# A change to a kernel

A Trainium2 kernel in Tile. Each change is traced through the code before it is run; then its result is given, and at the end why.

## The inputs

From the reference program:

~~~python
D_MODEL = 1024
BATCH = 1
SEQ = 512
DEPTH = 2
GLA_HEADS = 4
GLA_DK = D_MODEL // 2 // GLA_HEADS
GLA_DV = D_MODEL // GLA_HEADS
GLA_GATE_RANK = 16
GLA_TAU = 16.0
GLA_CHUNK = 64
NSA_HEADS = 16
NSA_GROUPS = 4
NSA_HPG = NSA_HEADS // NSA_GROUPS
NSA_HEAD_DIM = D_MODEL // NSA_HEADS
CMP_BLOCK = 32
CMP_STRIDE = 16
CMP_HIDDEN = 256
SLC_BLOCK = 64
SLC_TOP_N = 16
WINDOW = 512
Q_BLOCK = 128
ROPE_THETA = 500000.0
ROT_DIM = NSA_HEAD_DIM // 4
N_EXPERTS = 16
N_EXPERT_GROUPS = 4
EXPERTS_PER_GROUP = N_EXPERTS // N_EXPERT_GROUPS
TOP_K = 2
D_FF_EXPERT = D_MODEL // 4
DN_ALPHA = (2 * DEPTH) ** 0.25
DN_BETA = (8 * DEPTH) ** -0.25
LN_EPS = 1e-5
NEG = -1e30
BIG = 1e30
N_GLA_LAYERS = (DEPTH + 1) // 2
N_NSA_LAYERS = DEPTH // 2
GLA_IN = 2 * GLA_HEADS * GLA_DK + 2 * GLA_HEADS * GLA_DV + GLA_GATE_RANK
NSA_IN = NSA_HEADS * NSA_HEAD_DIM + 6 * NSA_GROUPS * NSA_HEAD_DIM + 3 * NSA_HEADS
kernel_name = 'hybrid_gla_nsa_moe_deepnorm'
_drawn_inputs = setup_inputs
def setup_inputs(seed: int = 0) -> dict:
    key = jax.random.key(seed)
    ks = jax.random.split(key, 20)
    f32 = jnp.float32
    def nrm(k, shape, scale):
        return jax.random.normal(k, shape, f32) * scale
    D = D_MODEL
    nG, nN = N_GLA_LAYERS, N_NSA_LAYERS
    cmp_in = CMP_BLOCK * NSA_HEAD_DIM
    return {
        'x': nrm(ks[0], (BATCH, SEQ, D), 1.0),
        'gla_w_in': nrm(ks[1], (nG, D, GLA_IN), D ** -0.5),
        'gla_w_gate_up': nrm(ks[2], (nG, GLA_GATE_RANK, GLA_HEADS * GLA_DK), GLA_GATE_RANK ** -0.5),
        'gla_b_gate': nrm(ks[3], (nG, GLA_HEADS * GLA_DK), 0.1),
        'gla_norm_g': 1.0 + nrm(ks[4], (nG, GLA_DV), 0.02),
        'gla_w_out': nrm(ks[5], (nG, GLA_HEADS * GLA_DV, D), DN_BETA * (GLA_HEADS * GLA_DV) ** -0.5),
        'nsa_w_in': nrm(ks[6], (nN, D, NSA_IN), D ** -0.5),
        'nsa_w_cmp_k1': nrm(ks[7], (nN, cmp_in, CMP_HIDDEN), cmp_in ** -0.5),
        'nsa_w_cmp_k2': nrm(ks[8], (nN, CMP_HIDDEN, NSA_HEAD_DIM), CMP_HIDDEN ** -0.5),
        'nsa_w_cmp_v1': nrm(ks[9], (nN, cmp_in, CMP_HIDDEN), cmp_in ** -0.5),
        'nsa_w_cmp_v2': nrm(ks[10], (nN, CMP_HIDDEN, NSA_HEAD_DIM), CMP_HIDDEN ** -0.5),
        'nsa_cmp_pe': nrm(ks[11], (nN, CMP_BLOCK, NSA_HEAD_DIM), 0.1),
        'nsa_w_out': nrm(ks[12], (nN, NSA_HEADS * NSA_HEAD_DIM, D), DN_BETA * (NSA_HEADS * NSA_HEAD_DIM) ** -0.5),
        'moe_w_router': nrm(ks[13], (D, N_EXPERTS), D ** -0.5),
        'moe_b_router': nrm(ks[14], (N_EXPERTS,), 0.01),
        'moe_w_gate': nrm(ks[15], (DEPTH, N_EXPERTS, D, D_FF_EXPERT), D ** -0.5),
        'moe_w_up': nrm(ks[16], (DEPTH, N_EXPERTS, D, D_FF_EXPERT), D ** -0.5),
        'moe_w_down': nrm(ks[17], (DEPTH, N_EXPERTS, D_FF_EXPERT, D), DN_BETA * D_FF_EXPERT ** -0.5),
        'ln_g': 1.0 + nrm(ks[18], (DEPTH, 2, D), 0.02),
        'ln_b': nrm(ks[19], (DEPTH, 2, D), 0.02),
    }
def setup_inputs(seed=0):
    import zlib
    import numpy as np
    out = dict(_drawn_inputs(seed))
    spreads = {}
    factors = {'gla_norm_g': 4.232, 'nsa_cmp_pe': 5.331}
    for name, (base, spread) in spreads.items():
        noise = np.random.default_rng([zlib.crc32(name.encode()), seed]).standard_normal(out[name].shape)
        drawn = base * np.exp(spread * noise) if base else spread * noise
        out[name] = __import__('jax').numpy.asarray(drawn.astype(out[name].dtype))
    for name, factor in factors.items():
        out[name] = (out[name] * factor).astype(out[name].dtype)
    return out
~~~

## The kernel

This version passes the check below. Parts that the changes do not touch are left out, as marked.

~~~python
import math
from contextlib import ExitStack, contextmanager
import concourse.bass as bass
import concourse.tile as tile
from concourse import mybir
from concourse._compat import with_exitstack
from concourse.masks import make_identity
F32 = mybir.dt.float32
F16 = mybir.dt.float16
BF16 = mybir.dt.bfloat16
I32 = mybir.dt.int32
U8 = mybir.dt.uint8
AF = mybir.ActivationFunctionType
OP = mybir.AluOpType
AX = mybir.AxisListType
P = 128
D = 1024
KT = 8
NT = 4
S = 512
WS = 64.0
IWS = 1.0 / WS
ALPHA = 4 ** 0.25
EPS = 1e-5
NE = 16
CAP = 96
# ... lines 27 to 33 stand in the diff
NHL = 4
HS = 16.0
NEG = -1e30
class Trunk:
    def __init__(self, ctx, tc, a, out):
        self.ctx, self.tc, self.nc, self.a, self.out = ctx, tc, tc.nc, a, out
        pool = lambda name, bufs, **kw: ctx.enter_context(tc.tile_pool(name=name, bufs=bufs, **kw))
        self.cst = pool("cst", 1)
        self.wp = pool("wp", 1)
        self.xp = pool("xp", 1)
        self.ps = pool("ps", 8, space=bass.MemoryType.PSUM)
        self.dr = pool("dr", 1, space=bass.MemoryType.DRAM)
        self.ph, self.big, self.na2 = None, None, 0
        self.wx, self.nwx, self.unit = None, 0, 0
        self.queue = []
        self.consts()
    @contextmanager
    def phase(self, name, na2=0):
        old = self.ph, self.big, self.na2
        with self.tc.tile_pool(name=name, bufs=1, reuse_waits="tile") as p:
            self.ph = p
            if na2:
                self.big, self.na2 = p, na2
            yield
        self.ph, self.big, self.na2 = old
    def later(self, *fns):
        self.queue.extend(fns)
    def pump(self, n=None):
        n = len(self.queue) if n is None else min(n, len(self.queue))
        for _ in range(n):
            self.queue.pop(0)()
    def drain(self):
        while self.queue:
            self.pump()
    def const(self, shape, dt, name):
        return self.cst.tile(shape, dt, name=name, tag=name)
    def bank(self, dt=F32):
        return self.ps.tile([P, 512] if dt == F32 else [P, 1024], dt, name="bank", tag="bank")
    def xtile(self, name):
        return self.xp.tile([P, D], F32, name=name, tag="x", bufs=5)
    def A2(self, name="A2"):
        return self.big.tile([P, D], F32, name=name, tag="A2", bufs=self.na2)
    def xt_tile(self, name="xt"):
        return self.xp.tile([P, 2, KT, P], F16, name=name, tag="T", bufs=5)
    def tmp(self, shape, dt, tag, bufs=2):
        return self.ph.tile(shape, dt, name=tag, tag=tag, bufs=bufs)
# ... lines 80 to 93 left out
    def bcast(self, name, row, n, pool=None, tag=None):
        t = (pool or self.cst).tile([P, n], F32, name=tag or name, tag=tag or name)
        self.nc.sync.dma_start(t, bass.AP(tensor=row.tensor, offset=row.offset, ap=[[0, P], [1, n]]))
        return t
    def ln_params(self, i):
        r = []
        for n in ("lng", "lnb"):
            row = self.a[n][i:i + 1]
            t = self.ph.tile([P, D], F32, name=n, tag="ln", bufs=2)
# ... lines 103 to 122 stand in the diff
        hl = self.const([P, 2, n], F16, name)
        nc.scalar.activation(hl[:, 0], src, AF.Copy, scale=scale)
        nc.vector.scalar_tensor_tensor(hl[:, 1], src, scale, hl[:, 0], op0=OP.mult, op1=OP.subtract)
        return hl
    def hilo(self, hi, lo, src):
        self.nc.scalar.activation(hi, src, AF.Copy)
        self.nc.vector.tensor_sub(lo, src, hi)
# ... lines 130 to 138 left out
        ps = self.bank()
# ... lines 140 to 145 left out
    def proj_moving(self, out, w, xt):
        nc = self.nc
        for k in range(KT):
            s = slice(k * 256, (k + 1) * 256)
            nc.tensor.matmul(out, xt[0][:, k], w[0][:, s], start=(k == 0), stop=False)
            nc.tensor.matmul(out, xt[0][:, k], w[1][:, s], start=False, stop=False)
            nc.tensor.matmul(out, xt[1][:, k], w[0][:, s], start=False, stop=(k == KT - 1))
    def load_x(self):
        nc, a = self.nc, self.a
        xT = [self.ph.tile([P, KT, S], F16, name=f"xT{i}", tag="xT", bufs=2) for i in range(2)]
        for k in range(0, KT, 2):
            st = self.wp.tile([P, 2048], F32, name="wst", tag="wst", bufs=NST)
# ... lines 158 to 166 left out
    def transpose_split(self, src, name):
        nc = self.nc
        xt = self.xt_tile(name)
        for half in range(2):
            ps = self.bank()
            for j in range(4):
                k = half * 4 + j
                nc.tensor.transpose(ps[:, j * P:(j + 1) * P], src[:, k * P:(k + 1) * P], self.identf)
            v = ps.rearrange("p (k t) -> p k t", k=4)
            self.hilo(xt[:, 0, half * 4:half * 4 + 4], xt[:, 1, half * 4:half * 4 + 4], v)
        return [xt[:, 0], xt[:, 1]]
    def rsqrt(self, v, n, name):
        nc = self.nc
        t = self.tmp([P, 3, n], F32, "rsq" + name, 2)
        y, u = t[:, 0], t[:, 1]
        nc.vector.tensor_scalar(u.bitcast(I32), v.bitcast(I32), 1, None, op0=OP.logical_shift_right)
        nc.vector.tensor_scalar(y.bitcast(I32), u.bitcast(I32), -1.0, float(0x5F3759DF), op0=OP.mult, op1=OP.add)
        for _ in range(3):
            nc.vector.scalar_tensor_tensor(u, y, -0.5, y, op0=OP.mult, op1=OP.mult)
# ... lines 186 to 224 stand in the diff
        xt = self.xT[t] = self.transpose_split(self.x[t], f"xt{t}")
        o = self.bank()[:, :NE]
        for k in range(KT):
            s = slice(k * NE, (k + 1) * NE)
# ... lines 229 to 235 stand in the diff
        W = a["gla_in"]
        wl = self.split_small(sm["gl"], KT * 16, "wl")
        wgu = self.const([16, 512], F32, "wgu")
        nc.sync.dma_start(wgu, a["gla_gu"])
        ps = self.bank()
        for k in range(KT):
            s = slice(k * 16, (k + 1) * 16)
            nc.tensor.matmul(ps[:16], wl[:, 0, s], xT[0][:, k, :], start=(k == 0), stop=False)
            nc.tensor.matmul(ps[:16], wl[:, 0, s], xT[1][:, k, :], start=False, stop=False)
            nc.tensor.matmul(ps[:16], wl[:, 1, s], xT[0][:, k, :], start=False, stop=(k == KT - 1))
# ... lines 246 to 287 left out
        q2, k2T, dec, PT = [None] * 4, [None] * 4, [], [None] * 4
# ... lines 289 to 363 left out
    def gla_out(self, q2, k2T, dec, PT, v, gr):
        nc = self.nc
        st = [None] * 4
        def heads(p):
# ... lines 368 to 371 left out
            for h in range(4):
                hs = slice(h * 256, (h + 1) * 256)
# ... lines 374 to 395 left out
            for h in range(4):
                hs = slice(h * 256, (h + 1) * 256)
# ... lines 398 to 411 left out
    def moe_consts(self):
        nc = self.nc
        ws = self.small["wr"]
# ... lines 415 to 430 left out
        self.before = self.const([P, P], F16, "before")
        nc.vector.tensor_scalar(self.before, jp, 0.0, None, op0=OP.is_gt)
        self.yslots = self.dr.tile([SLOTS, D], F32, name="yslots")
# ... lines 434 to 436 left out
    def route(self):
        nc = self.nc
        T = lambda shape, name, dt=F32: self.tmp(shape, dt, "rt_" + name, 1)
        V = nc.vector
        s = self.rs
        V.tensor_scalar(s, s, 0.5, 0.5, op0=OP.mult, op1=OP.add)
# ... lines 443 to 453 left out
        V.tensor_tensor(t2, t2, t3, op=OP.max)
# ... lines 455 to 469 left out
        V.tensor_scalar(pen, ing1, 1.0, 1e30, op0=OP.subtract, op1=OP.mult)
# ... lines 471 to 474 left out
        oh = T([P, 2, NT, NE], "oh")
        first_max(mb, self.erank, NE, oh[:, 0], "a")
        V.scalar_tensor_tensor(mb, oh[:, 0], -2e30, mb, op0=OP.mult, op1=OP.add)
        first_max(mb, self.erank, NE, oh[:, 1], "b")
        o16 = T([P, NT, NE], "o16", F16)
        V.tensor_add(o16, oh[:, 0], oh[:, 1])
        pp = self.bank()
        for t in range(NT):
            for u in range(t + 1):
                nc.tensor.matmul(pp[:, t * NE:(t + 1) * NE], self.before if u == t else self.ones, o16[:, u],
                                 start=(u == 0), stop=(u == t))
        pc = pp[:, NT * NE:(NT + 1) * NE]
        for u in range(NT):
            nc.tensor.matmul(pc, self.ones, o16[:, u], start=(u == 0), stop=(u == NT - 1))
# ... lines 489 to 495 stand in the diff
        o2 = oh.rearrange("p c t e -> p c (t e)")
        V.tensor_mul(pr, o2, ov.rearrange("p t e -> p (t e)")[:, None, :].to_broadcast([P, 2, NT * NE]))
        sl = self.tmp([P, 2 * NT], F32, "rt_sl", 1)
        V.tensor_reduce(sl, pr.rearrange("p c (t e) -> p (c t) e", e=NE), axis=AX.X, op=OP.add)
        gi = self.tmp([P, 2 * NT], I32, "rt_gi", 2)
        V.tensor_scalar(gi, sl, float(SLOTS - 1), None, op0=OP.min)
        cm = self.tmp([P, 1], F32, "rt_cm", 1)
        V.tensor_reduce(cm, pc, axis=AX.X, op=OP.max)
        ci = self.tmp([P, 1], I32, "rt_ci", 2)
        V.tensor_copy(ci, cm)
        V.tensor_mul(pr, o2, s.rearrange("p t e -> p (t e)")[:, None, :].to_broadcast([P, 2, NT * NE]))
        gw = self.tmp([P, 2, NT], F32, "rt_gw", 2)
        V.tensor_reduce(gw.rearrange("p c t -> p (c t)"), pr.rearrange("p c (t e) -> p (c t) e", e=NE),
                        axis=AX.X, op=OP.add)
        sm = T([P, NT], "sm")
        V.tensor_add(sm, gw[:, 0], gw[:, 1])
        V.reciprocal(sm, sm)
        V.tensor_mul(gw, gw, sm[:, None, :].to_broadcast([P, 2, NT]))
        V.tensor_scalar(gw, gw, 1.0 / ALPHA, None, op0=OP.mult)
        gm = self.tmp([P, NT, NE], F32, "rt_gm", 2)
        V.tensor_mul(gm, oh[:, 0], gw[:, 0][:, :, None].to_broadcast([P, NT, NE]))
# ... lines 517 to 535 stand in the diff
            oh = self.tmp([P, NT, CAP], F16, "ohe", 3)
            for t in range(NT):
                nc.gpsimd.tensor_scalar(oh[:, t], self.icap, px[:, t, e:e + 1], None, op0=OP.is_equal)
            xh = self.tmp([P, 2, KT, CAP], F16, "xh", 2)
            for half in range(2):
                ps = self.bank()
                for j in range(4):
                    k = half * 4 + j
                    o = ps[:, j * CAP:(j + 1) * CAP]
                    for t in range(NT):
                        for i in range(2):
                            nc.tensor.matmul(o, xs[t][:, i, k * P:(k + 1) * P], oh[:, t], start=(t == 0 and i == 0),
# ... lines 548 to 560 stand in the diff
                    o = hp[:, (2 * i + fb) * CAP:(2 * i + fb + 1) * CAP]
                    for k in range(KT):
                        s = slice(k * 256 + fb * P, k * 256 + fb * P + P)
                        nc.tensor.matmul(o, w[0][:, s], xh[:, 0, k], start=(k == 0), stop=False)
                        nc.tensor.matmul(o, w[1][:, s], xh[:, 0, k], start=False, stop=False)
                        nc.tensor.matmul(o, w[0][:, s], xh[:, 1, k], start=False, stop=(k == KT - 1))
            sg = self.tmp([P, 2 * CAP], F32, "sg", 2)
            nc.scalar.activation(sg, hp[:, :2 * CAP], AF.Silu, scale=IWS)
            h = self.tmp([P, 2 * CAP], F32, "h", 2)
            nc.vector.scalar_tensor_tensor(h, hp[:, 2 * CAP:4 * CAP], HS * IWS, sg, op0=OP.mult, op1=OP.mult)
            hh = self.tmp([P, 2, 2, CAP], F16, "hh", 2)
            h3 = h.rearrange("p (f c) -> p f c", f=2)
# ... lines 573 to 578 stand in the diff
                for fb in range(2):
                    s = slice(fb * D + n * 512, fb * D + n * 512 + 512)
# ... lines 581 to 620 stand in the diff
                    ps = []
                    for w in (wg, wu):
                        b = self.bank()
                        for t in range(NT):
                            o = b[:, t * P:(t + 1) * P]
                            for k in range(KT):
                                s = slice(k * 256 + fb * P, k * 256 + fb * P + P)
                                nc.tensor.matmul(o, w[0][:, s], xT[t][0][:, k], start=(k == 0), stop=False)
                                nc.tensor.matmul(o, w[1][:, s], xT[t][0][:, k], start=False, stop=False)
                                nc.tensor.matmul(o, w[0][:, s], xT[t][1][:, k], start=False, stop=(k == KT - 1))
                        ps.append(b)
                    sg = self.A2("dsg")
                    nc.scalar.activation(sg[:, :S], ps[0], AF.Silu, scale=IWS)
                    nc.vector.scalar_tensor_tensor(sg[:, S:], ps[1], HS * IWS, sg[:, :S], op0=OP.mult, op1=OP.mult)
                    self.hilo(hh[:, 0, fb], hh[:, 1, fb], sg[:, S:])
                for t in range(NT):
                    ts = slice(t * P, (t + 1) * P)
                    for n in range(2):
                        py = self.bank()
                        for fb in range(2):
                            s = slice(fb * D + n * 512, fb * D + n * 512 + 512)
# ... lines 642 to 648 stand in the diff
        T = lambda shape, name, dt=BF16: self.tmp(shape, dt, name, 1)
        self.identb = T([P, P], "identb")
        nc.vector.tensor_copy(self.identb, self.identf)
# ... lines 652 to 677 left out
        nc.vector.tensor_add(x2, x2, w)
    def k_layout(self, kt, kf):
        nc = self.nc
# ... lines 681 to 700 stand in the diff
        rc = sm["rc"].rearrange("p (t d) -> p t d", t=NT)
        rs = sm["rs"].rearrange("p (t d) -> p t d", t=NT)
        ngw = self.split_small(sm["ng"], KT * 48, "ngs")
        kcA, kcB, vc = PT([P, P], "kcA"), PT([P, P], "kcB"), PT([P, 129], "vc")
        kA = [PT([P, 4, S], f"kA{b}") for b in range(2)]
        kB = [PT([P, 4, S], f"kB{b}") for b in range(2)]
        V = [[PT([P, 4, 129], f"V{b}{t}") for t in range(NT)] for b in range(2)]
        qA = [PT([P, NT, 4, P], f"qA{g}") for g in range(4)]
# ... lines 709 to 715 stand in the diff
            for t in range(NT):
                o = gb[:, t * 48:(t + 1) * 48]
                for k in range(KT):
                    s = slice(k * 48, (k + 1) * 48)
                    nc.tensor.matmul(o, xt[t][0][:, k], ngw[:, 0, s], start=(k == 0), stop=False)
                    nc.tensor.matmul(o, xt[t][0][:, k], ngw[:, 1, s], start=False, stop=False)
                    nc.tensor.matmul(o, xt[t][1][:, k], ngw[:, 0, s], start=False, stop=(k == KT - 1))
            g1 = gate.rearrange("p t h b -> p (t h b)")
            nc.scalar.activation(g1, gb[:, :NT * 48], AF.Tanh, scale=0.5 * IWS)
# ... lines 725 to 730 stand in the diff
                nc.scalar.activation(cf[:, :, 1], src, AF.Copy, scale=IWS)
                def post(j):
                    pt = self.bank()
                    for g in range(4):
                        nc.tensor.transpose(pt[:, g * P:(g + 1) * P], cf[:, j * 4 + g].rearrange("p a d -> p (a d)"),
                                            self.identf)
                    t = tp * 2 + j
                    for par in range(2):
                        r = slice(par * 64, par * 64 + 64)
                        sv = pt[r].rearrange("p (g c o e) -> p g c o e", g=4, o=8, e=2)[:, :, :, :, par]
                        dv = lambda i: pl[kind][r, i, :, 0:128].rearrange(
                            "p o (g c) -> p g c o", g=4)[:, :, t * 8:t * 8 + 8]
                        for g in range(4):
                            nc.scalar.copy(dv(0)[:, g], sv[:, g])
                            nc.vector.tensor_sub(dv(1)[:, g], sv[:, g], dv(0)[:, g])
# ... lines 746 to 748 left out
        def compress(kind, b, w):
            p = pl[kind]
            if b == 0:
                pe = sm["pe"].rearrange("p (s o) -> p o s", s=2)
                nc.scalar.copy(p[:, 0, :, 128:130], pe)
                nc.vector.tensor_sub(p[:, 1, :, 128:130], pe, p[:, 0, :, 128:130])
                hm[kind] = T([P, 2, 2, P], "hm" + kind), self.split_small(sm["w2" + kind], 128, "w2" + kind)
            h, w2 = hm[kind]
            o = self.bank()[:, :129]
            for j in range(16):
                ws = slice(j * P, (j + 1) * P)
                rhs = [p[:, i, j % 8, j // 8:j // 8 + 129] for i in range(2)]
                nc.tensor.matmul(o, w[0][:, ws], rhs[0], start=(j == 0), stop=False)
                nc.tensor.matmul(o, w[0][:, ws], rhs[1], start=False, stop=False)
                nc.tensor.matmul(o, w[1][:, ws], rhs[0], start=False, stop=(j == 15))
            bias = T([P, 1], "cb", F32, 2)
            nc.vector.tensor_scalar(bias, o[:, 128:129], IWS, None, op0=OP.mult)
            hx = T([P, 2, P], "hx", F32, 2)
            nc.vector.tensor_scalar(hx[:, 0], o[:, 0:128], IWS, bias, op0=OP.mult, op1=OP.add)
            nc.scalar.activation(hx[:, 1], hx[:, 0], AF.Tanh, scale=0.5)
            nc.vector.scalar_tensor_tensor(hx[:, 0], hx[:, 1], 1.0, hx[:, 0], op0=OP.add, op1=OP.mult)
            self.hilo(h[:, b, 0], h[:, b, 1], hx[:, 0])
            if b == 1:
                self.later(lambda: compress2(kind))
        def compress2(kind):
            h, w2 = hm[kind]
            po = self.bank()[:, :64]
            for b in range(2):
                ws = slice(b * 64, (b + 1) * 64)
# ... lines 778 to 792 left out
            def post():
                pt = self.bank(F16)
                nc.tensor.transpose(pt[:, 0:128], kt[:, 0:128], self.ident)
# ... lines 796 to 801 stand in the diff
            def evac(tp, ps):
                kf = T([P, 2, 4, 64], "kf", F32, 2)
                nc.scalar.activation(flat(kf), flat(ps), AF.Copy, scale=IWS)
                self.rope(kf, bc(rc, tp), bc(rs, tp), [P, 2, 4, 8])
                kt = PE([P, 8, 198], "kt")
# ... lines 807 to 809 left out
                def post(i, n):
                    pt = self.bank(F16)
                    for jh in range(8):
                        nc.tensor.transpose(pt[:n, jh * P:(jh + 1) * P], kt[:, jh, i * 128:i * 128 + n], self.ident)
                    dst = (kA, kB)[i][b][:n, :, tp * 256:(tp + 1) * 256].rearrange("p g (j k) -> p g j k", j=2)
                    src = pt[:n].rearrange("p (j g k) -> p g j k", j=2, g=4)
                    if i == 0:
                        nc.scalar.copy(dst, src)
                    else:
                        nc.vector.tensor_copy(dst, src)
# ... lines 820 to 831 left out
        def evac_q(g):
            def evac(tp, ps):
# ... lines 834 to 836 left out
                nc.scalar.activation(flat(qf), flat(ps), AF.Copy, scale=IWS / 8)
                self.rope(qf, bc(rc, tp), bc(rs, tp), [P, 2, 4, 8])
                for j in range(2):
                    qt = QT[g][:, tp * 2 + j]
                    nc.scalar.copy(qt[:, :, 64:128], qf[:, j])
                    nc.vector.tensor_sub(qt[:, :, 0:64], qf[:, j], qt[:, :, 64:128])
                def post():
                    pt = self.bank(F16)
                    for j in range(2):
                        for h in range(4):
                            nc.tensor.transpose(pt[:, (j * 4 + h) * P:(j * 4 + h + 1) * P],
# ... lines 848 to 854 stand in the diff
            mm = T([P, 3, NT, 4], "mm", F32, 2)
            def cmp():
                mc = self.bank()
# ... lines 858 to 861 left out
                        c = (t * 4 + h) * 32
                        nc.tensor.matmul(mc[:, c:c + 32], qA[g][:, t, h], kcA[:, g * 32:(g + 1) * 32], start=False,
                                         stop=(t == 3 and h == 3), skip_group_check=True)
# ... lines 865 to 874 stand in the diff
                        nc.tensor.matmul(o, qA[g][:, t, h0 + i], kA[b][:, g, :n], start=True, stop=False)
                        nc.tensor.matmul(o[:, n - P:], self.identb, self.mq, start=False, stop=True)
                    nc.vector.tensor_reduce(mm[:, b, t, h0:h0 + hb], sc[:, :hb * n].rearrange("p (h n) -> p h n", h=hb),
                                            axis=AX.X, op=OP.max)
            def fin():
                mt = QT[g][:, :, :, 128:134].rearrange("p t h (b e) -> p b t h e", b=3)
                nc.vector.tensor_scalar(mt[:, :, :, :, 0], mm, -1.0, None, op0=OP.mult)
                nc.vector.scalar_tensor_tensor(mt[:, :, :, :, 1], mm, -1.0, mt[:, :, :, :, 0], op0=OP.mult,
                                               op1=OP.subtract)
            def post(tp):
                pt = self.bank(F16)
                for j in range(2):
                    for h in range(4):
                        c = (j * 4 + h) * P
                        nc.tensor.transpose(pt[:70, c:c + P], QT[g][:, tp * 2 + j, h, 64:134], self.ident)
                nc.scalar.copy(qB[g][:70, tp * 2:tp * 2 + 2].rearrange("p t q -> p (t q)"), pt[:70])
# ... lines 891 to 900 stand in the diff
            for j in range(2):
# ... lines 902 to 921 stand in the diff
        return kcA, kcB, vc, kA, kB, V, qA, qB, gate
    def nsa_attn(self, T, kcA, kcB, vc, kA, kB, V, qA, qB, gate):
        nc = self.nc
# ... lines 925 to 927 left out
        def split(hi, lo, src, diag):
# ... lines 929 to 935 left out
        def cmp_scores(t):
# ... lines 937 to 939 left out
            for g in range(4):
                gs = slice(g * 32, (g + 1) * 32)
# ... lines 942 to 950 left out
        def scores(t, g, b):
            ph = self.wp.tile([P, 4, 2, S], F16, name="ph", tag="wst", bufs=NST)
            for j in range(t, -1, -1):
                st = self.bank()
# ... lines 955 to 965 left out
        def pv(t, g, b, ph):
            ob = self.bank()
            for h in range(4):
                hs = slice(h * P, (h + 1) * P)
# ... lines 970 to 975 left out
        def cmp_pv(g, pch):
            gs = slice(g * 32, (g + 1) * 32)
            ob = self.bank()
            for h in range(4):
                hs = slice(h * P, (h + 1) * P)
# ... lines 981 to 1000 left out
        order = [(t, g, b) for t in (3, 2, 1, 0) for g in range(4) for b in range(2)]
# ... lines 1002 to 1030 left out
def trunk_kernel(ctx: ExitStack, tc: tile.TileContext, a, out, stage=99):
# ... lines 1032 to 1035 left out
    for layer in range(2):
        if layer == 0:
            with m.phase("gla", 8):
                with m.phase("glap"):
                    g = m.gla(m.load_x())
                with m.phase("glao"):
                    m.out_proj_begin([m.load_unit(a["gla_out"][u]) for u in range(4)], *m.ln_params(0))
                    m.gla_out(*g)
        else:
# ... lines 1045 to 1055 stand in the diff
def layout(inputs):
    import numpy as np
    f = {k: np.ascontiguousarray(np.asarray(v)) for k, v in inputs.items()}
# ... lines 1059 to 1063 left out
    gw = f["gla_w_in"][0]
    nw = f["nsa_w_in"][0]
    x = f["x"][0]
    half = 8
# ... lines 1068 to 1082 left out
    wg, wu, wd = f["moe_w_gate"], f["moe_w_up"], f["moe_w_down"]
# ... lines 1084 to 1106 left out
~~~

## The check

Each version is built for the chip and then run in the instruction-level simulator with its race detector on. The run must end, and the outputs must be finite and agree with the reference within bounds. A version can fail by a data race, a semaphore race, a deadlock, NaN or inf, wrong values, a read of memory that it has not written, or a refusal by the build. The simulator fills memory that was never written with NaN and refuses most reads of bytes that still belong to an earlier tile. Tile gives a tile its slot at its first write; tiles of one tag take their slots in the order in which the code first writes them, while other ready work may be reordered; a deadlock over slots is found when the kernel is built.

## Change 1, to the kernel above

~~~diff
--- before.py
+++ after.py
@@ -27,7 +27,8 @@
 SLOTS = NE * CAP
 GTOP = 16.0
 NWX = 3
-PUMP = 4
+PUMP = 5
+NSA_FIRST = (4, 6, 8, 0)
 WCH = 2
 NB = 12
 NST = 3
@@ -103,20 +104,25 @@
             self.nc.sync.dma_start(t, bass.AP(tensor=row.tensor, offset=row.offset, ap=[[0, P], [1, D]]))
             r.append(t)
         return r
-    def load_unit(self, src):
-        nc = self.nc
+    def load_unit(self, src, after=(), wx=None):
+        nc, tc = self.nc, self.tc
         i = self.unit
         self.unit += 1
         st = self.wp.tile([P, 2048], F32, name="wst", tag="wst", bufs=NST)
         nc.sync.dma_start(st, src)
-        if self.wx is not None and i % (NHL + self.nwx) >= NHL:
+        if wx is None:
+            wx = self.wx is not None and i % (NHL + self.nwx) >= NHL
+        if wx:
             hl = self.wx.tile([P, 2, 2048], F16, name="whx", tag="whx", bufs=self.nwx)
         else:
             hl = self.wp.tile([P, 2, 2048], F16, name="whl", tag="whl", bufs=NHL)
-        for c in range(WCH):
-            s = slice(c * 2048 // WCH, (c + 1) * 2048 // WCH)
-            nc.scalar.activation(hl[:, 0, s], st[:, s], AF.Copy, scale=WS)
-            nc.vector.scalar_tensor_tensor(hl[:, 1, s], st[:, s], WS, hl[:, 0, s], op0=OP.mult, op1=OP.subtract)
+        with ExitStack() as order:
+            for ins in after:
+                order.enter_context(tc.issue_after(ins.ins))
+            for c in range(WCH):
+                s = slice(c * 2048 // WCH, (c + 1) * 2048 // WCH)
+                nc.scalar.activation(hl[:, 0, s], st[:, s], AF.Copy, scale=WS)
+                nc.vector.scalar_tensor_tensor(hl[:, 1, s], st[:, s], WS, hl[:, 0, s], op0=OP.mult, op1=OP.subtract)
         return hl[:, 0], hl[:, 1]
     def split_small(self, src, n, name, scale=WS):
         nc = self.nc
@@ -186,39 +192,45 @@
             nc.vector.tensor_mul(u, u, v)
             nc.vector.scalar_tensor_tensor(y, u, 1.5, y, op0=OP.add, op1=OP.mult)
         return y
-    def layer_norm(self, r, sums, lng, lnb, t):
-        nc = self.nc
+    def ln_stats(self, r, half):
+        if half == 0:
+            self.bn = self.tmp([P, 2, 6], F32, "bn", 4)
+        self.nc.vector.bn_stats(self.bn[:, half], r[:, half * 512:half * 512 + 512])
+    def layer_norm(self, r, lng, lnb):
+        nc = self.nc
+        V = nc.vector
         st = self.tmp([P, 6], F32, "lnst", 4)
-        if len(sums) == 2:
-            nc.vector.tensor_scalar(st[:, 0:1], sums[0], sums[1], -1.0 / D, op0=OP.add, op1=OP.mult)
-        else:
-            nc.vector.tensor_scalar(st[:, 0:1], sums[0], -1.0 / D, None, op0=OP.mult)
-        junk = self.tmp([P, D], F16, "junk", 1)
-        nc.scalar.activation(junk, r, AF.Square, bias=st[:, 0:1], accum_out=st[:, 1:2])
-        nc.vector.tensor_scalar(st[:, 2:3], st[:, 1:2], 1.0 / D, EPS / (ALPHA * ALPHA), op0=OP.mult, op1=OP.add)
-        y = self.rsqrt(st[:, 2:3], 1, "l")
-        nc.vector.scalar_tensor_tensor(r, r, st[:, 0:1], lng, op0=OP.add, op1=OP.mult)
-        nc.vector.scalar_tensor_tensor(r, r, y, lnb, op0=OP.mult, op1=OP.add)
-        return r
+        mean, v, u, z = st[:, 0:1], st[:, 2:3], st[:, 3:4], st[:, 4:5]
+        V.bn_aggr(st[:, 0:2], self.bn.rearrange("p a b -> p (a b)"))
+        V.tensor_scalar(v, st[:, 1:2], 2.0 ** 26, EPS / (ALPHA * ALPHA) * 2.0 ** 26, op0=OP.mult, op1=OP.add)
+        V.tensor_scalar(u.bitcast(I32), v.bitcast(I32), 1, None, op0=OP.logical_shift_right)
+        V.tensor_scalar(z.bitcast(I32), u.bitcast(I32), -1.0, float(0x5F3759DF) - 2.0 ** 31, op0=OP.mult, op1=OP.add)
+        for c in (3.0, 12.0, 768.0):
+            V.tensor_scalar(u, v, z, z, op0=OP.mult, op1=OP.mult)
+            V.scalar_tensor_tensor(z, u, c, z, op0=OP.subtract, op1=OP.mult)
+        for h in range(2):
+            s = slice(h * 512, h * 512 + 512)
+            V.scalar_tensor_tensor(r[:, s], r[:, s], mean, lng[:, s], op0=OP.subtract, op1=OP.mult)
+            V.scalar_tensor_tensor(r[:, s], r[:, s], z, lnb[:, s], op0=OP.mult, op1=OP.add)
     def out_proj_begin(self, w, lng, lnb):
         self.op = w, lng, lnb
-        self.oT, self.xT, self.sums = [None] * NT, [None] * NT, [None] * NT
+        self.oT, self.xT = [None] * NT, [None] * NT
         self.rs = self.xp.tile([P, NT, NE], F32, name="rs", tag="rs", bufs=2)
     def out_proj(self, t, half):
         nc = self.nc
         w, lng, lnb = self.op
         if half == 0:
             self.r = self.xtile(f"r{t}")
-            self.sums[t] = self.tmp([P, 2], F32, "rsum", 4)
-        r, sums = self.r, self.sums[t]
+        r = self.r
         ps = self.bank()
         for u in range(2):
             self.proj_moving(ps[:, u * 256:(u + 1) * 256], w[half * 2 + u], self.oT[t])
         hs = slice(half * 512, half * 512 + 512)
-        nc.vector.scalar_tensor_tensor(r[:, hs], ps, IWS / ALPHA, self.x[t][:, hs], op0=OP.mult, op1=OP.add,
-                                       accum_out=sums[:, half:half + 1])
+        nc.vector.scalar_tensor_tensor(r[:, hs], ps, IWS / ALPHA, self.x[t][:, hs], op0=OP.mult, op1=OP.add)
+        self.ln_stats(r, half)
         if half == 1:
-            self.x[t] = self.layer_norm(r, [sums[:, 0:1], sums[:, 1:2]], lng, lnb, t)
+            self.layer_norm(r, lng, lnb)
+            self.x[t] = r
             self.later(lambda: self.finish(t))
     def finish(self, t):
         nc = self.nc
@@ -229,7 +241,7 @@
             nc.tensor.matmul(o, xt[0][:, k], self.wr[:, 0, s], start=(k == 0), stop=False)
             nc.tensor.matmul(o, xt[0][:, k], self.wr[:, 1, s], start=False, stop=False)
             nc.tensor.matmul(o, xt[1][:, k], self.wr[:, 0, s], start=False, stop=(k == KT - 1))
-        nc.scalar.activation(self.rs[:, t], o, AF.Tanh, scale=0.5 * IWS)
+        self.scored = nc.scalar.activation(self.rs[:, t], o, AF.Tanh, scale=0.5 * IWS)
     def gla(self, xT):
         nc, a = self.nc, self.a
         sm = self.small
@@ -489,7 +501,7 @@
         pos = pp[:, :NT * NE].rearrange("p (t e) -> p t e", t=NT)
         px = self.tmp([P, NT, NE], F32, "rt_px", 2)
         V.scalar_tensor_tensor(px, pos, 1.0, o16, op0=OP.add, op1=OP.mult)
-        V.tensor_scalar(px, px, -1.0, None, op0=OP.add)
+        self.routed = V.tensor_scalar(px, px, -1.0, None, op0=OP.add)
         ov = T([P, NT, NE], "ov")
         V.tensor_add(ov, px, self.ebase[:, None, :].to_broadcast([P, NT, NE]))
         pr = T([P, 2, NT * NE], "pr")
@@ -517,19 +529,28 @@
         g2 = T([P, NT, NE], "g2")
         V.tensor_mul(g2, oh[:, 1], gw[:, 1][:, :, None].to_broadcast([P, NT, NE]))
         V.tensor_add(gm, gm, g2)
-        return px, gi, gw, gm, ci
-    def moe(self, layer, xT, lng, lnb, last=False):
+        fit = T([P, 1], "fit")
+        V.tensor_scalar(fit, cm, float(CAP), None, op0=OP.is_le)
+        gs = T([P, NT, NE], "gs")
+        V.tensor_scalar(gs, gm, fit, None, op0=OP.mult)
+        gh = self.tmp([P, NT, NE, 2], F16, "rt_gh", 1)
+        V.tensor_copy(gh[..., 0], gs)
+        V.tensor_sub(gh[..., 1], gs, gh[..., 0])
+        return px, gi, gh, gm, ci
+    def moe(self, layer, xT, lng, lnb, prefetch=None):
         nc, a = self.nc, self.a
-        px, gi, gw, gm, ci = self.route()
+        px, gi, gh, gm, ci = self.route()
         xs = []
         for t in range(NT):
             v = self.tmp([P, 2, D], F16, "xs", NT)
-            self.hilo(v[:, 0], v[:, 1], self.x[t])
+            nc.scalar.activation(v[:, 0], self.x[t], AF.Copy)
+            nc.gpsimd.tensor_sub(v[:, 1], self.x[t], v[:, 0])
             xs.append(v)
         W, XH = {}, {}
         def load(e):
             if e < NE:
-                W[e] = [self.load_unit(a["moe"][layer, e, i]) for i in range(3)]
+                after = (self.routed, self.scored) if e == 1 else ()
+                W[e] = [self.load_unit(a["moe"][layer, e, i], after) for i in range(3)]
         def dispatch(e):
             if e >= NE:
                 return
@@ -548,13 +569,18 @@
                                              stop=(t == NT - 1 and i == 1))
                 v = ps[:, :4 * CAP].rearrange("p (k c) -> p k c", k=4)
                 self.hilo(xh[:, 0, half * 4:half * 4 + 4], xh[:, 1, half * 4:half * 4 + 4], v)
-            XH[e] = xh
+            o = ps[:CAP, 4 * CAP:4 * CAP + 2]
+            for t in range(NT):
+                nc.tensor.matmul(o, oh[:, t], gh[:, t, e], start=(t == 0), stop=(t == NT - 1))
+            g = self.tmp([P, 3], F32, "gslot", 2)
+            nc.scalar.activation(g[:CAP, 1:3], o, AF.Copy, scale=IWS / HS, accum_out=g[:CAP, 0:1])
+            XH[e] = xh, g[:CAP, 0:1]
         load(0)
         dispatch(0)
         load(1)
         for e in range(NE):
             wg, wu, wd = W.pop(e)
-            xh = XH.pop(e)
+            xh, gs = XH.pop(e)
             hp = self.bank()
             for i, w in enumerate((wg, wu)):
                 for fb in range(2):
@@ -573,6 +599,8 @@
             self.hilo(hh[:, 0], hh[:, 1], h3)
             dispatch(e + 1)
             load(e + 2)
+            if e == NE - 2 and prefetch:
+                prefetch()
             y = self.A2("y")
             for n in range(2):
                 py = self.bank()
@@ -581,40 +609,25 @@
                     nc.tensor.matmul(py[:CAP], hh[:, 0, fb], wd[0][:, s], start=(fb == 0), stop=False)
                     nc.tensor.matmul(py[:CAP], hh[:, 0, fb], wd[1][:, s], start=False, stop=False)
                     nc.tensor.matmul(py[:CAP], hh[:, 1, fb], wd[0][:, s], start=False, stop=(fb == 1))
-                nc.scalar.activation(y[:CAP, n * 512:(n + 1) * 512], py[:CAP], AF.Copy, scale=IWS / HS)
+                nc.scalar.activation(y[:CAP, n * 512:(n + 1) * 512], py[:CAP], AF.Copy, scale=gs)
             nc.sync.dma_start(self.yslots[e * CAP:(e + 1) * CAP, :], y[:CAP])
-        fs = []
+        for c, t in ((0, 0), (0, 1), (1, 0), (0, 2), (1, 1), (0, 3), (1, 2), (1, 3)):
+            j = c * NT + t
+            nc.gpsimd.indirect_dma_start(
+                out=self.x[t], out_offset=None, in_=self.yslots[:],
+                in_offset=bass.IndirectOffsetOnAxis(ap=gi[:, j:j + 1], axis=0), compute_op=OP.add)
+        self.dense_moe(layer, xT, gm, ci)
         for t in range(NT):
-            y = self.wp.tile([P, 2, D], F32, name="yg", tag="wst", bufs=NST)
-            for c in range(2):
-                j = c * NT + t
-                nc.gpsimd.indirect_dma_start(
-                    out=y[:, c], out_offset=None, in_=self.yslots[:],
-                    in_offset=bass.IndirectOffsetOnAxis(ap=gi[:, j:j + 1], axis=0))
-            f = self.A2("f")
-            nc.scalar.activation(f, y[:, 0], AF.Copy, scale=gw[:, 0, t:t + 1])
-            nc.vector.scalar_tensor_tensor(f, y[:, 1], gw[:, 1, t:t + 1], f, op0=OP.mult, op1=OP.add)
-            fs.append(f)
-        self.dense_moe(layer, xT, gm, ci, fs)
-        xo = []
-        for t in range(NT):
-            sums = self.tmp([P, 2], F32, "rsum", 4)
-            r = self.xtile(f"r{t}")
-            nc.vector.scalar_tensor_tensor(r, self.x[t], 1.0, fs[t], op0=OP.mult, op1=OP.add,
-                                           accum_out=sums[:, 0:1])
-            self.x[t] = self.layer_norm(r, [sums[:, 0:1]], lng, lnb, t)
-            if not last:
-                xo.append(self.transpose_split(self.x[t], f"xt{t}"))
-        return xo
-    def dense_moe(self, layer, xT, gm, ci, fs):
+            for half in range(2):
+                self.ln_stats(self.x[t], half)
+            self.layer_norm(self.x[t], lng, lnb)
+    def dense_moe(self, layer, xT, gm, ci):
         nc, tc, a = self.nc, self.tc, self.a
         load = nc.values_load(ci[0:1, 0:1], min_val=0, max_val=2 * S)
         with tc.If(load > CAP):
-            for t in range(NT):
-                nc.vector.memset(fs[t], 0.0)
             nc.vector.tensor_scalar(gm, gm, IWS / HS, None, op0=OP.mult)
             with tc.For_i(0, NE, 1) as e:
-                wg, wu, wd = (self.load_unit(a["moe"][layer, bass.ds(e, 1), i].rearrange("o p f -> (o p) f"))
+                wg, wu, wd = (self.load_unit(a["moe"][layer, bass.ds(e, 1), i].rearrange("o p f -> (o p) f"), wx=True)
                               for i in range(3))
                 hh = self.A2("dhh").bitcast(F16).rearrange("p (i f s) -> p i f s", i=2, f=2)
                 for fb in range(2):
@@ -642,7 +655,7 @@
                             nc.tensor.matmul(py, hh[:, 0, fb, ts], wd[0][:, s], start=(fb == 0), stop=False)
                             nc.tensor.matmul(py, hh[:, 0, fb, ts], wd[1][:, s], start=False, stop=False)
                             nc.tensor.matmul(py, hh[:, 1, fb, ts], wd[0][:, s], start=False, stop=(fb == 1))
-                        f = fs[t][:, n * 512:(n + 1) * 512]
+                        f = self.x[t][:, n * 512:(n + 1) * 512]
                         nc.vector.scalar_tensor_tensor(f, py, gm[:, t, bass.ds(e, 1)], f, op0=OP.mult, op1=OP.add)
     def nsa_consts(self):
         nc = self.nc
@@ -681,20 +694,20 @@
         nc.scalar.copy(kt[..., 0:64], kf)
         nc.vector.tensor_copy(kt[..., 64:128], kt[..., 0:64])
         nc.vector.tensor_sub(kt[..., 128:192], kf, kt[..., 0:64])
-    def nsa(self, xt):
+    def nsa(self, first):
         nc, a = self.nc, self.a
         self.nsa_consts()
         base = self.ph
         T = lambda shape, name, dt=F16, bufs=1: self.tmp(shape, dt, name, bufs)
         PT = lambda shape, name, dt=F16: base.tile(shape, dt, name=name, tag=name, bufs=1)
         with self.phase("nsap"):
-            n = self.nsa_proj(xt, T, PT)
+            n = self.nsa_proj(first, T, PT)
             self.drain()
         with self.phase("nsaa", 2):
             self.out_proj_begin([self.load_unit(a["nsa_out"][u]) for u in range(4)], *self.ln_params(2))
             self.nsa_attn(T, *n)
         return self.xT
-    def nsa_proj(self, xt, T, PT):
+    def nsa_proj(self, first, T, PT):
         nc, a = self.nc, self.a
         sm = self.small
         W = a["nsa_in"]
@@ -709,7 +722,7 @@
         qB = [PT([P, NT, S], f"qB{g}") for g in range(4)]
         gate = PT([P, NT, 16, 3], "gate", F32)
         PE = lambda shape, name, dt=F16: self.ph.tile(shape, dt, name=name, tag="pe", bufs=5)
-        pl = {k: PE([P, 2, 8, 130], "pl" + k) for k in "kv"}
+        pl = {}
         flat = lambda v: v.rearrange("p j h d -> p (j h d)")
         def gates():
             gb = self.bank()
@@ -725,6 +738,8 @@
             nc.vector.tensor_scalar(g1, g1, 0.5, 0.5, op0=OP.mult, op1=OP.add)
         def evac_c(kind):
             def evac(tp, ps):
+                if tp == 0:
+                    pl[kind] = PE([P, 2, 8, 130], "pl" + kind)
                 cf = PE([P, 8, 2, 64], "cf", F32)
                 src = ps.rearrange("p j h d -> p (j h) d")
                 nc.scalar.activation(cf[:, :, 0], src, AF.Copy, scale=IWS)
@@ -796,6 +811,7 @@
                 nc.tensor.transpose(pt[:70, 128:256], kt[:, 128:198], self.ident)
                 nc.scalar.copy(kcA, pt[:, 0:128])
                 nc.scalar.copy(kcB[:70], pt[:70, 128:256])
+                maxima(0)
             self.later(post)
         bc = lambda t, tp: t[:, tp * 2:tp * 2 + 2][:, :, None, :].to_broadcast([P, 2, 4, 8])
         def evac_k(b):
@@ -848,7 +864,7 @@
                                                 QT[g][:, tp * 2 + j, h, 0:128], self.ident)
                     nc.scalar.copy(flat(qA[g][:, tp * 2:tp * 2 + 2]), pt)
                 self.later(post)
-                if tp == 1:
+                if tp == 1 and g:
                     maxima(g)
             return evac
         def maxima(g):
@@ -865,10 +881,10 @@
                 m = mm[:, 2].rearrange("p t h -> p (t h)")
                 nc.vector.tensor_reduce(m, mc.rearrange("p (a c) -> p a c", c=32), axis=AX.X, op=OP.max)
                 nc.vector.tensor_scalar(m, m, -30000.0, None, op0=OP.max)
-            def part(t, b):
+            def part(t, b, h1):
                 n = (t + 1) * P
                 hb = (4, 2, 1, 1)[t]
-                for h0 in range(0, 4, hb):
+                for h0 in range(h1, h1 + (4, 4, 2, 2)[t], hb):
                     sc = self.bank()
                     for i in range(hb):
                         o = sc[:, i * n:(i + 1) * n]
@@ -891,10 +907,10 @@
             self.later(cmp)
             for t in range(NT):
                 for b in range(2):
-                    self.later(lambda t=t, b=b: part(t, b))
+                    for h1 in range(0, 4, (4, 4, 2, 2)[t]):
+                        self.later(lambda t=t, b=b, h1=h1: part(t, b, h1))
             self.later(fin, lambda: post(0), lambda: post(1))
-        steps = [("c", "k", 4), ("c", "v", 5), ("k", 0, 6), ("v", 0, 7), ("k", 1, 8), ("v", 1, 9)]
-        steps += [("q", g, g) for g in range(4)]
+        steps = [("c", "k"), ("k", 0), ("k", 1), ("q", 0)]
         evacs = {"c": evac_c, "k": evac_k, "v": evac_v, "q": evac_q}
         def project(kind, arg, w, tp):
             ps = self.bank()
@@ -902,20 +918,31 @@
                 self.proj_moving(ps[:, j * 256:(j + 1) * 256], w, xt[tp * 2 + j])
             self.pump(PUMP)
             evacs[kind](arg)(tp, ps.rearrange("p (j h d) -> p j h d", j=2, d=64))
-        ws = [self.load_unit(W[steps[i][2]]) for i in range(4)]
+        ws = first
+        xt = [None] * NT
         for tp in range(2):
+            ps = [self.bank() for _ in range(4)]
+            for j in range(2):
+                t = tp * 2 + j
+                xt[t] = self.transpose_split(self.x[t], f"xt{t}")
+                for i in range(4):
+                    self.proj_moving(ps[i][:, j * 256:(j + 1) * 256], ws[i], xt[t])
+                    if j == 0:
+                        self.pump(PUMP)
             for i in range(4):
-                project(steps[i][0], steps[i][1], ws[i], tp)
-        srcs = [a["ck1"][0], a["ck1"][1], W[8], a["cv1"][0], a["cv1"][1], W[9]] + [W[g] for g in range(4)]
-        run = [("k", 0), ("k", 1), steps[4], ("v", 0), ("v", 1)] + steps[5:]
+                evacs[steps[i][0]](steps[i][1])(tp, ps[i].rearrange("p (j h d) -> p j h d", j=2, d=64))
+        srcs = [a["ck1"][0], a["ck1"][1], W[1], W[2], W[3], W[5], W[7], W[9], a["cv1"][0], a["cv1"][1]]
+        run = [("ck", 0), ("ck", 1), ("q", 1), ("q", 2), ("q", 3), ("c", "v"), ("v", 0), ("v", 1), ("cv", 0), ("cv", 1)]
         ws = [self.load_unit(srcs[i]) for i in range(2)]
         gates()
         for i, r in enumerate(run):
             if i + 2 < len(srcs):
                 ws.append(self.load_unit(srcs[i + 2]))
-            if len(r) == 2:
-                self.pump()
-                compress(*r, ws[i])
+            if r[0] in ("ck", "cv"):
+                if i == 0:
+                    self.pump()
+                compress(r[0][1], r[1], ws[i])
+                self.pump(PUMP)
             else:
                 for tp in range(2):
                     project(r[0], r[1], ws[i], tp)
@@ -1045,11 +1072,14 @@
             if stage < 2:
                 break
             with m.phase("nsa"):
-                m.nsa(m.xT)
+                m.nsa(first)
         if stage >= 2 * layer + 1:
             with m.phase(f"moe{layer}", 6), tc.tile_pool(name=f"wx{layer}", bufs=1, reuse_waits="tile") as wx:
                 m.wx, m.nwx = wx, NWX
-                m.xT = m.moe(layer, m.xT, *m.ln_params(2 * layer + 1), last=bool(layer))
+                def prefetch():
+                    first.extend(m.load_unit(a["nsa_in"][u], wx=False) for u in NSA_FIRST)
+                first = []
+                m.moe(layer, m.xT, *m.ln_params(2 * layer + 1), prefetch=None if layer else prefetch)
                 m.wx = None
     for t in range(NT):
         nc.sync.dma_start(out[t * P:(t + 1) * P, :], m.x[t])
~~~

### Trace

1. The hunks in order.
   - Constants: `PUMP` 4 to 5; `NSA_FIRST = (4, 6, 8, 0)`.
   - `load_unit`: `after` and `wx` arguments, `issue_after` around the splits; tags `wst`, `whl`, `whx`.
   - `ln_stats`/`layer_norm`: `bn_stats`, `bn_aggr`, a new Newton chain in `lnst`; `r` updated in place.
   - `out_proj`, `finish`: statistics calls; `self.scored` kept.
   - `route`: `self.routed`, `fit`, `gs`, `rt_gh`.
   - `moe`: gate matmuls into columns 384:386 of the second dispatch bank, `gslot` (2 buffers), prefetch, accumulating gathers into `self.x[t]`.
   - `dense_moe`: adds into `self.x[t]`, weights in `whx`.
   - `nsa_proj`: `pl` allocated late, `maxima(0)` moved, `part` split by `h1`, a new step list, four open banks, `pump()` only at `i == 0`.
   - `trunk_kernel`: passes `first`.

2. Does the Newton chain give 1/sqrt? The seed constant is 0x5F3759DF - 2^31, so the integer sets the sign bit and z = -y0. With c = 3, z = (v·y0² - 3)(-y0) = 2·y1. With c = 12, (4v·y1² - 12)(2·y1) = -16·y2. With c = 768, (256v·y2² - 768)(-16·y2) = 8192·y3. v carries 2^26, whose inverse root is 2^-13, and 8192 = 2^13. The scale cancels. The two pointer scalars `z, z` are both fp32, so they share a dtype, as the Trainium skill's DVE scalar-operand page requires. `mean` is subtracted with `op0=OP.subtract`, so its sign is right.

3. `bn` is [P, 2, 6]. Each half is written by `self.ln_stats(r, half)` before `bn_aggr` reads 12 values. Both halves come from the same t, as with `self.r`. Closed.

4. Does the slot-gate matmul damage the bank? The hi/lo reads of `ps[:, :4 * CAP]` stand before it in the code, and all four dispatch groups have stopped. Its `start=(t == 0)` clears bits over the bank, but no group is open (the Trainium skill's PSUM page: bits, not data). Columns 384 and 385 are below 512. Tile orders same-bank accesses of two engines. ACT copies both columns and `accum_out` sums them into `g[:CAP, 0:1]`. Dispatch e+1 takes the second `gslot`, and e's value is read before dispatch e+2. Closed.

5. Is the routed sum the same? y is multiplied by the gate, times IWS/HS, per slot. Each of the 96 rows of all 16 experts is written, and `gi` is capped at 1535. On overflow `fit` is 0, so the rows are 0, and the dense path then adds directly to x. The two accumulates onto one `x[t]` are tracked writes of the same tile; the skill demands a semaphore wait between them, and Tile generates semaphores for such a pair. `xs` reads x earlier. GpSimd's `tensor_sub` has SBUF operands only.

6. Can the prefetch deadlock? At e = 14 its four `whl` writes need slots that experts 13, 14 and 15 release. Expert 15's weights were requested at e = 13, and its compute uses no `wst` and no new `whl`. Unready splits wait while ready later work proceeds. Dense uses three `whx` with three buffers. `first` is read by `m.nsa(first)` before layer 1 rebinds it. No cycle shows.

7. First projection loop: four `ps` banks stay open, transposes and posts use the other four one after another, and none of the posts depends on an open `ps`. The order j = 0 then j = 1 inside a bank completes one group before the next. `NSA_FIRST` = 4, 6, 8, 0 matches c-k, k0, k1, q0.

8. Who writes `pl["v"]` before `compress("v", 0)` reads it? The old loop called `self.pump()`, a full flush, before every compress. The new one has `if i == 0: self.pump()`. The writes of `pl[kind][r, i, :, 0:128]` are inside `post(j)` of `evac_c`. The lines that schedule it (746 to 748) are left out; its form, a nested `post` like those closed by `self.later(post)`, points to the queue. The count below rests on that.

9. Items from one `maxima(g)`: 1 for `cmp`; parts per b are 1+1+2+2 = 6, so 12; then `fin` and two posts. Total 16. A q evac adds 1 post per tp.
   - i = 0: full flush; after compress the queue is empty.
   - i = 1: `compress2` is queued and pumped (n = 1), and it queues its post: 1.
   - i = 2 (q1), tp 0: n = 1, the post runs and `maxima(0)` appends 16, evac adds 1: 17. tp 1: 17-5+1+16 = 29.
   - i = 3 (q2): 25, then 37.
   - i = 4 (q3): 33, then 45.
   - i = 5 (c, v), with two posts per tp: tp 0 is 45-5+2 = 42; tp 1 is 42-5+2 = 39. The c-v posts are the last four.
   - i = 6 (v0): 34, 29. i = 7 (v1): 24, 19, taking no v posts; any would stand behind the c-v posts and leave their place unchanged.
   - i = 8: `compress("v", 0)` runs with 15 items still in front of the four c-v posts.

10. Could the count be rescued? `later` extends at the end and `pump` pops from the front, so nothing overtakes. Even one post per tp would leave it behind the same q backlog. The k side is safe: its posts go in the i = 0 flush.

11. What compress does then: for b = 0 it writes only `p[:, 0, :, 128:130]` and `p[:, 1, :, 128:130]`, which gives `plv` its slot. The matmuls then read `p[:, i, j % 8, j // 8:j // 8 + 129]`, so for j = 0 columns 0 to 128, of which 0 to 127 have no writer yet. Tile orders accesses as traced, so the later posts become writes after these reads. The `pe` slot holds unwritten bytes or those of an earlier `cf` or `kt`. `self.drain()` comes after `nsa_proj`, too late.

12. Other places: `issue_after` only places the splits of `load(1)` behind `self.routed` (Vector) and `self.scored` (Scalar) on their engines, both issued earlier. `maxima(0)` follows the `kcA`/`kcB` copies, and qA[0], kA, kB were flushed at i = 0. `maxima(1..3)` follows in the queue. These close.

13. Forecast: the arithmetic and MoE changes hold. The removed flush before the v compression lets its matmuls read `plv` before any post fills it, on every schedule. The first failure expected is the read of bytes never written or of another tile, with NaN in outputs only if that read were let through. The remaining doubt is the unprinted scheduling line of `evac_c`.

Verdict before the run: it reads memory that it has not written, or goes out of bounds (chance of passing: 8 in 100).

### Result

The version read memory that it had not written, or went out of bounds.

~~~text
RuntimeError: Attempt to read data for sbuf tensor plv_8566 (id: 533) accessed memory that's potentially conflicting with
  - QT_7877 (line 724, id: 509)
~~~

## Trying a fix

Steps 8 to 11 found this fault. `plv_8566` (id 533) is the read side and `QT_7877` (id 509) the earlier holder of its bytes. Flushing before the first compression of each kind supplies the missing `plv` writes and leaves the new step order standing.

~~~diff
--- before.py
+++ after.py
@@ -940,5 +940,5 @@
                 ws.append(self.load_unit(srcs[i + 2]))
             if r[0] in ("ck", "cv"):
-                if i == 0:
+                if r[1] == 0:
                     self.pump()
                 compress(r[0][1], r[1], ws[i])
~~~

At i = 0 nothing changes. At i = 8 `pump()` empties the queue, about 19 items, so the c-v posts are traced before `compress("v", 0)`. The `pe` tag then likely needs at most QT2, QT3, two `cf` tiles and `plv`, which is its 5 buffers, and the older QT readers come earlier in the queue. The remaining risk is a race or wrong value further on that the first message hid. Chance of passing: 84 in 100.

The patched version passed the check.

The run confirms the cure, and the check found no further fault behind it; the patched version was not run on a chip. Given up is the bounded spread of the last 15 maxima items, which run in one flush at i = 8. Moving `("c", "v")` ahead of the q steps would be another place, untested. The forecast's count of `pe` tiles guesses at the left-out allocation of `QT`, as its "likely" admits.

## Why change 1 failed

The deciding rule is in the code: `later` extends at the end and `pump` pops from the front, so a bounded pump reaches a queued writer only after everything ahead of it. Before the change, `("c", "v")` stood in the first projection loop, whose bounded pumps ran its posts before any compress; the full `self.pump()` ahead of every compress was a second guard for these lines. A chip would multiply whatever bytes the slot then held, by the message those of `QT`, and would give wrong results; that was not run.

The trace in hindsight. The forecast was right. Steps 8 to 11 decided it; the counts 16, 29, 37, 45, 39 and 19, with 15 items in front, recompute the same. One statement is false, and one placement is loose.

Step 11: "those of an earlier `cf` or `kt`". The message names `QT_7877`. Its "line 724" counts, from the hunk header, to `PE = lambda`, so `QT` shares tag `pe`; its allocation is not printed.

Steps 10 and 12 place the k-side posts in the flush at i = 0. Those of tp = 0 can already run in the four bounded pumps of tp = 1; the flush takes whatever is left, so they stay safe.

Steps 8 and 9 rested on the left-out scheduling line of `evac_c`; the message and the passing run fit that reading. Step 6 argued without the unit indices that pick `whl` or `whx`. The patched version keeps that prefetch, so it met no deadlock in the check.

To carry over. When a full flush of a deferred-work queue becomes a bounded pump, count the items ahead of each queued writer up to the traced point where its tile is first read, including the work newly moved into that queue.
